# A change to a kernel

A Trainium2 kernel in Tile for eight cores. Each change is traced through the code before it is run; then its result is given, and at the end why.

## The inputs

From the reference program:

~~~python
D_MODEL = 1024
BATCH = 1
SEQ = 256
DEPTH = 2
GRID_W = 64
CTX_LEN = 256
M_HEADS = 4
M_DQK = 128
M_DV = 256
M_CHUNK = 64
M_QK = M_HEADS * M_DQK
M_V = M_HEADS * M_DV
M_GATES = 2 * 2 * M_HEADS
A_HEADS = 8
A_KV_HEADS = 2
A_GROUP = A_HEADS // A_KV_HEADS
A_HD = 128
A_Q = A_HEADS * A_HD
A_KV = A_KV_HEADS * A_HD
Q_BLOCK = 128
ROPE_THETA = 10000.0
C_WIDTH = D_MODEL
CONV_K = 3
D_FF = 4 * D_MODEL
N_MOD = 6
EPS = 1e-6
COL_SIZES = (M_QK, M_QK, M_V, M_V, M_GATES, A_Q, A_KV, A_KV, C_WIDTH, C_WIDTH, C_WIDTH, D_MODEL, D_MODEL, D_MODEL)
IN_COLS = sum(COL_SIZES)
kernel_name = 'hybrid_mlstm_gqa_shortconv_prefix_block'
_drawn_inputs = setup_float32
def setup_float32(seed: int = 0) -> dict:
    key = jax.random.key(0)
    ks = jax.random.split(key, 24)
    nrm = jax.random.normal
    f32 = jnp.float32
    ib = 0.1 * nrm(ks[8], (DEPTH, 2, 1, M_HEADS), f32)
    fb = 3.0 + jnp.linspace(0.0, 3.0, M_HEADS, dtype=f32)[None, None, None, :] + 0.1 * nrm(ks[9], (DEPTH, 2, 1, M_HEADS), f32)
    return {
        'x': nrm(ks[0], (BATCH, SEQ, D_MODEL), f32),
        'c': nrm(ks[1], (BATCH, D_MODEL), f32),
        'ctx': nrm(ks[2], (BATCH, CTX_LEN, D_MODEL), f32),
        'c_ctx': nrm(ks[3], (D_MODEL,), f32),
        'w_ada': nrm(ks[4], (DEPTH, D_MODEL, N_MOD * D_MODEL), f32) * (0.5 * D_MODEL ** -0.5),
        'b_ada': 0.02 * nrm(ks[5], (DEPTH, N_MOD * D_MODEL), f32),
        'norm1': 1.0 + 0.05 * nrm(ks[6], (DEPTH, D_MODEL), f32),
        'norm2': 1.0 + 0.05 * nrm(ks[7], (DEPTH, D_MODEL), f32),
        'w_in': nrm(ks[10], (DEPTH, D_MODEL, IN_COLS), f32) * D_MODEL ** -0.5,
        'mlstm_gate_b': jnp.concatenate([ib, fb], axis=2),
        'mlstm_norm': 1.0 + 0.05 * nrm(ks[11], (DEPTH, M_V), f32),
        'q_norm': 1.0 + 0.05 * nrm(ks[12], (DEPTH, A_HD), f32),
        'k_norm': 1.0 + 0.05 * nrm(ks[13], (DEPTH, A_HD), f32),
        'conv_w': nrm(ks[14], (DEPTH, CONV_K, C_WIDTH), f32) * CONV_K ** -0.5,
        'w_proj_m': nrm(ks[15], (DEPTH, M_V, D_MODEL), f32) * M_V ** -0.5,
        'w_proj_a': nrm(ks[16], (DEPTH, A_Q, D_MODEL), f32) * A_Q ** -0.5,
        'w_proj_c': nrm(ks[17], (DEPTH, C_WIDTH, D_MODEL), f32) * C_WIDTH ** -0.5,
        'w_out': nrm(ks[18], (DEPTH, D_MODEL, D_MODEL), f32) * D_MODEL ** -0.5,
        'w_up': nrm(ks[19], (DEPTH, D_MODEL, D_FF), f32) * D_MODEL ** -0.5,
        'w_down': nrm(ks[20], (DEPTH, D_FF, D_MODEL), f32) * D_FF ** -0.5,
        'final_norm': 1.0 + 0.05 * nrm(ks[21], (D_MODEL,), f32),
    }
def setup_float32(seed=0):
    import zlib
    import numpy as np
    out = dict(_drawn_inputs(seed))
    spreads = {}
    factors = {'mlstm_norm': 8.0, 'q_norm': 8.0, 'k_norm': 8.0}
    for name, (base, spread) in spreads.items():
        noise = np.random.default_rng([zlib.crc32(name.encode()), seed]).standard_normal(out[name].shape)
        drawn = base * np.exp(spread * noise) if base else spread * noise
        out[name] = __import__('jax').numpy.asarray(drawn.astype(out[name].dtype))
    for name, factor in factors.items():
        out[name] = (out[name] * factor).astype(out[name].dtype)
    return out
def setup_inputs():
    return {k: jnp.asarray(v).astype(jnp.bfloat16) for k, v in setup_float32(0).items()}
~~~

## The kernel

This version passes the check below. Parts that the changes do not touch are left out, as marked.

~~~python
import numpy as np
import concourse.bass as bass
from concourse import mybir
BF = mybir.dt.bfloat16
F32 = mybir.dt.float32
AF = mybir.ActivationFunctionType
OP = mybir.AluOpType
AX = mybir.AxisListType
EPS = 1e-6
COL = dict(mq=0, mk=512, mv=1024, mo=2048, mg=3072, aq=3088, ak=4112, av=4368,
           u=4624, gb=5648, gc=6672, ga=7696, gB=8720, gC=9744)
GROUPS = [list(range(8))]
NEG = -1.0e30
def input_shard_spec():
    return {}
def _tables():
    pos = np.arange(256)
    inv = 10000.0 ** (-np.arange(32, dtype=np.float32) / 32.0)
    ang = np.stack([pos // 64, pos % 64], -1).astype(np.float32)[:, :, None] * inv.astype(np.float32)
    cs, sn = np.cos(ang), np.sin(ang)
    cosf = np.stack([cs, cs], 2).reshape(256, 128)
    sinf = np.stack([-sn, sn], 2).reshape(256, 128)
    rope = np.stack([cosf, sinf], 1).reshape(2, 128, 2, 128).transpose(1, 0, 2, 3)
# ... lines 24 to 35 left out
def kernel(tc, ins, outs):
    K(tc, ins, outs).run()
class K:
    def __init__(self, tc, ins, outs):
        self.tc, self.ins, self.outs, self.nc = tc, ins, outs, tc.nc
        self.last_mm = {}
    def mm(self, out, lhsT, rhs, start, stop, key):
        tc, nc = self.tc, self.nc
        i = nc.tensor.matmul(out, lhsT, rhs, start=start, stop=stop)
        self._chain(i, key)
        return i
    def tr(self, out, in_, ident, key):
        i = self.nc.tensor.transpose(out, in_, ident)
        self._chain(i, key)
        return i
    def _chain(self, i, key):
        k = id(key)
        if k in self.last_mm and not getattr(self, "ordered", False):
            self.tc.add_manual_dep(i.ins, self.last_mm[k][0].ins.name, mybir.DependencyInfo(
                mybir.DependencyClass.NoSync, mybir.DependencyReason.DATA), reason="bank order")
        self.last_mm[k] = (i, key)
    def psum(self, dt=F32):
        self.np_ = getattr(self, "np_", 0) + 1
        n = 512 if dt == F32 else 1024
        return self.pp.tile([128, n], dt, name=f"ps{self.np_}", tag="ps")
    def warm(self, n):
        p = self.psum()
        for _ in range(n):
            self.mm(p[:], self.ones[:], self.ones[:].unsqueeze(1).to_broadcast([128, 4, 128]), True, True, p)
    def sb(self, shape, dt, name, tag=None, bufs=None):
        kw = {}
        if bufs:
            kw["bufs"] = bufs
        return self.pool.tile(shape, dt, name=name, tag=tag or name, **kw)
    def keep(self, shape, dt, name):
        d = self.__dict__.setdefault("kept", {})
        if name not in d:
            d[name] = self.sb(shape, dt, name)
        return d[name]
    def rsqrt(self, ms, name):
        y = self.sb(list(ms.shape), F32, name + "y", tag="nwy", bufs=2)
        self.nc.gpsimd.tensor_scalar(y[:], ms, EPS, None, op0=OP.add)
        self.nc.gpsimd.tensor_tensor(y[:], y[:], self.mhalf[:].to_broadcast(list(ms.shape)), op=OP.pow)
        return y
    def rsqrt_act(self, src, shape, scale, name):
        x = self.sb(shape, F32, name + "l", tag="lnx", bufs=2)
        y = self.sb(shape, F32, name + "e", tag="lny", bufs=2)
        self.nc.scalar.activation(x[:], src, AF.Sqrt, bias=self.eps[:, 0:1], scale=scale)
        self.nc.vector.reciprocal(y[:], x[:])
        return y
    def act_table(self, f, dep=None):
        d = self.sb([128, 1], F32, "tdum", bufs=2)
        self.nc.scalar.activation(d[:], self.eps[:] if dep is None else dep, f, scale=0.0, bias=self.eps[:, 0:1])
    def run(self):
        tc, nc, ins = self.tc, self.nc, self.ins
        self.pid = pid = nc.partition_id()
        self.head = pid // 2
        self.half = pid % 2
        with tc.tile_pool(name="sb", bufs=1) as self.pool, \
                tc.tile_pool(name="w", bufs=1) as self.wp, \
                tc.tile_pool(name="ps", bufs=8, space=bass.MemoryType.PSUM) as self.pp:
            self.body()
    def after(self, inst, dep):
        self.tc.add_manual_dep(inst.ins, dep.ins.name, mybir.DependencyInfo(
            mybir.DependencyClass.Sync, mybir.DependencyReason.DATA), reason="DMA queue order")
    def ld(self, out, in_, gate=None):
        i = self.nc.sync.dma_start(out=out, in_=in_)
        if gate is not None:
            self.after(i, gate)
        return i
    def load_win(self, l, names, gate=None):
        nc, ins, wp, pid = self.nc, self.ins, self.wp, self.pid
        w = ins["w_in"]
        W = self.W
        def src(c0, off, n):
            return w[l, :, bass.ds(off + c0, n)].rearrange("(k p) c -> p k c", p=128)
        for nm in names:
            n = dict(mg=16, mv=256, mo=256, at=384).get(nm, 128)
            W[nm] = wp.tile([128, 8, n], BF, name=f"w{nm}{l}", tag="w" + nm)
            if nm == "mg":
                self.ld(W[nm][:], w[l, :, 3072:3088].rearrange("(k p) c -> p k c", p=128), gate)
            elif nm == "at":
                kv = (pid // 4) * 128
                for j, (sn, off) in enumerate((("aq", pid * 128), ("ak", kv), ("av", kv))):
                    self.ld(W["at"][:, :, j * 128:(j + 1) * 128], src(COL[sn], off, 128), gate)
            elif nm[0] == "m":
                self.ld(W[nm][:], src(COL[nm], self.head * n, n), gate)
            else:
                self.ld(W[nm][:], src(COL[nm], pid * 128, 128), gate)
    def load_post(self, l, names, gate=None):
        nc, ins, wp, pid = self.nc, self.ins, self.wp, self.pid
        W = self.W
        for nm in names:
            if nm[0] == "p":
                W[nm] = wp.tile([128, 8, 128], BF, name=f"w{nm}{l}", tag="w" + nm)
                src = ins["w_proj_" + nm[1]][l, :, bass.ds(pid * 128, 128)].rearrange("(k p) c -> p k c", p=128)
            elif nm == "out":
                W[nm] = wp.tile([128, 8, 1024], BF, name=f"wout{l}", tag="wout")
                for h in range(2):
                    self.ld(W[nm][:, 4 * h:4 * h + 4, :], ins["w_out"][l, h * 512:(h + 1) * 512, :].rearrange("(k p) c -> p k c", p=128), gate[h] if type(gate) is tuple else gate)
                continue
            elif nm == "up":
                W[nm] = wp.tile([128, 8, 512], BF, name=f"wup{l}", tag="wup")
                src = ins["w_up"][l, :, bass.ds(pid * 512, 512)].rearrange("(k p) c -> p k c", p=128)
            else:
                W[nm] = wp.tile([128, 4, 1024], BF, name=f"wdown{l}", tag="wdown")
                src = ins["w_down"][l, bass.ds(pid * 512, 512), :].rearrange("(j p) c -> p j c", p=128)
            self.ld(W[nm][:], src, gate)
    def load_ada(self, l, c0, n, parts, gate=None):
        o = 0
        for t in parts:
            m = t.shape[2]
            self.ld(t, self.ins["w_ada"][l, :, bass.ds(self.pid * n + (c0 + o), m)].rearrange("(k p) c -> p k c", p=128), gate)
            o += m
    def mods(self, parts, bias, dst):
        n = sum(t.shape[2] for t in parts) // 128
        pm = self.psum()
        i = 0
        for t in parts:
            for u in range(t.shape[2] // 128):
                for k in range(8):
                    self.mm(pm[:, i * 2:i * 2 + 2], t[:, k, u * 128:(u + 1) * 128], self.sc[:, k, :], k == 0, k == 7, pm)
                i += 1
        m = self.sb([128, n, 2], F32, f"mods{n}")
        self.last = self.nc.vector.tensor_tensor(m[:], pm[:, 0:2 * n].rearrange("p (a b) -> p a b", b=2), bias.unsqueeze(2).to_broadcast([128, n, 2]), op=OP.add)
        self.bcast(dst, m[:], "R p a b -> S p R a b")
        return m
    def body(self):
# ... lines 164 to 167 left out
        self.W = {}
        ENG = mybir.EngineType
# ... lines 170 to 172 left out
        adaA = self.wp.tile([128, 8, 256], BF, name="adaA", tag="wmo")
# ... lines 174 to 187 left out
        self.rope = sb([128, 2, 2, 128], F32, "rope")
# ... lines 189 to 193 left out
        with tc.manual_schedule(engines={ENG.PE, ENG.Activation, ENG.DVE, ENG.SP, ENG.Pool}):
# ... lines 195 to 208 left out
            with tc.collective(replica_groups=GROUPS, shared_outs=[self.modA[:]], sems=1) as cc:
# ... lines 210 to 246 left out
                D = sb([128, 2, 4, 128], BF, "D", tag="GS")
# ... lines 248 to 288 left out
        G = sb([128, 8, 2], F32, "G00")
# ... lines 290 to 297 left out
        self.gb = sb([128, 2], F32, "gb")
# ... lines 299 to 317 left out
        with tc.manual_schedule(engines={ENG.PE, ENG.Pool}):
# ... lines 319 to 321 left out
            adaB = self.wp.tile([128, 8, 512], BF, name="adaB", tag="wup")
            self.load_ada(0, 2048, 512, [adaB[:]])
            with tc.collective(replica_groups=GROUPS, shared_outs=[B0[nm][:] for nm in ("yc", "ya", "ym")] + [self.modB0[:]], sems=4) as cc:
                self.cc, self.sem_i = cc, 0
                W1 = {}
                def swap(f):
                    W0, self.W = self.W, W1
                    f()
                    self.W = W0
                def late():
                    late_setup()
                    self.load_post(0, ("out",), self.last_tm)
                def modb0():
                    self.mods([adaB[:]], self.cols[:, 18:22], self.modB0)
                    self.make_G(0, 1)
                    self.load_post(0, ("up", "down"))
                self.load_post(0, ("pc", "pa", "pm"))
                for _ in self.mixers(0, B0, {"late": late, "mod": modb0}):
                    pass
        with tc.manual_schedule(engines={ENG.PE, ENG.Pool, ENG.DVE, ENG.Activation}):
            B0.update(C0 := self.ybufs(0))
            B1 = {"xn1_%d" % s: sb([128, 8, 256], BF, f"xn1_{s}_1", tag=f"X{s}") for s in range(2)}
            with tc.collective(replica_groups=GROUPS, shared_outs=[t[:] for t in C0.values()] + [t[:] for t in B1.values()] + [self.modB1[:]], sems=11) as cc:
                self.cc, self.sem_i = cc, 0
                self.act_table(AF.Sqrt, self.th[:, 2, 0:1])
                shift_rows, s1, s2, stat2, up, down, fin = self.post(0, B0)
                xn = [None, None]
                swap(lambda: self.load_win(1, ("at", "u"), self.last_th))
                s1()
                shift_rows(0)
                s2(0)
                s2(1)
                stat2(0)
                shift_rows(1)
                stat2(1)
                self.gains(1)
                self.warm(2)
                ada1 = [self.wp.tile([128, 8, c], BF, name=f"ada1{t}", tag=t) for t, c in (("wmo", 256), ("wgC", 128), ("wgB", 128), ("wga", 128), ("wmq", 128))]
                parts = [t[:] for t in ada1]
                self.load_ada(1, 0, 768, parts, self.last_r2)
                swap(lambda: self.load_win(1, ("gc", "gb", "mk", "mg")))
                up(0)
                up(1, (0,))
                down(0)
                self.mods(parts, self.cols[:, 22:28], self.modB1)
                self.make_G(1, 0)
                self.make_G(1, 1)
                swap(lambda: self.load_win(1, ("mq", "mv", "mo")))
                up(1, (1,))
                xn[0] = fin(0)
                def n0():
                    self.norm_ag(0, xn[0], 1, 0, 32, B1["xn1_0"])
                down(1, {1: n0})
                self.warm(3)
                swap(lambda: self.load_win(1, ("gC", "gB", "ga"), self.last_xn))
                xn0 = self.last_xn
                def ctx():
                    xn[1] = fin(1)
                def ctx2():
                    self.norm_ag(1, xn[1], 1, 0, 32, B1["xn1_1"])
                    swap(lambda: self.load_post(1, ("out",), (xn0, self.last_xn)))
                self.W = W1
                self.xres = xn
                l1 = self.mixers(1, B1, {"ctx": ctx, "ctx2": ctx2})
                next(l1)
            for nm in ("yc", "ya", "ym"):
                B1[nm] = sb([128, 8, 256], BF, f"{nm}1", tag=nm)
            with tc.collective(replica_groups=GROUPS, shared_outs=[B1[nm][:] for nm in ("yc", "ya", "ym")], sems=3) as cc:
                self.cc, self.sem_i = cc, 0
                next(l1, None)
            B1.update(C1 := self.ybufs(1))
            with tc.collective(replica_groups=GROUPS, shared_outs=[t[:] for t in C1.values()], sems=8) as cc:
                self.cc, self.sem_i = cc, 0
                self.act_table(AF.Sqrt, self.th[:, 2, 0:1])
                shift_rows, s1, s2, stat2, up, down, fin = self.post(1, B1)
                xf = [None, None]
                s1()
                shift_rows(0)
                s2(0)
                s2(1)
                stat2(0)
                shift_rows(1)
                stat2(1)
                self.warm(2)
                up(0), up(1, (0,)), down(0), up(1, (1,)), down(1)
                for s in range(2):
                    xf[s] = fin(s)
            fin = [sb([128, 8, 128], BF, f"fin{s}", tag=("yc", "ya")[s]) for s in range(2)]
            rr = [sb([128, 8, 16], F32, f"rr{s}") for s in range(2)]
            with tc.collective(replica_groups=GROUPS, shared_outs=[f[:] for f in fin + rr], sems=4) as cc:
                self.cc, self.sem_i = cc, 0
# ... lines 413 to 431 left out
    def ybufs(self, l):
        sb = self.sb
        T = 256 if l == 0 else 128
        B = {}
# ... lines 436 to 441 left out
    def bcast(self, dst, src, pat, kind="repeat"):
        return self.bcast_ap(dst[:], dst, src, pat, kind)
    def bcast_ap(self, dst_ap, dst, src, pat, kind="repeat"):
        cc = self.cc
        s = cc.sems[self.sem_i]
        self.sem_i += 1
        inc = cc.remote_dma_broadcast_einops(dst_ap, src, remote_sem=s, **{kind: pat})
        cc.wait_inc(s, inc, acquire=[dst_ap])
# ... lines 450 to 457 left out
    def make_G(self, l, which):
        j = 0 if which == 0 else 3
        g0 = (28 if which == 0 else 44) + l * 8
        G = self.sb([128, 8, 2], F32, f"G{l}{which}")
        gc = self.cols[:, g0:g0 + 8].unsqueeze(2).to_broadcast([128, 8, 2])
        if l == 0:
            self.nc.vector.scalar_tensor_tensor(G[:], self.modcol(l, j + 1), 1.0, gc, op0=OP.add, op1=OP.mult)
        else:
            self.nc.gpsimd.tensor_scalar(G[:], self.modcol(l, j + 1), 1.0, None, op0=OP.add)
            self.nc.gpsimd.tensor_tensor(G[:], G[:], gc, op=OP.mult)
        self.G[l, which] = G
# ... lines 469 to 475 left out
    def stat(self, x, t):
        return self.rsqrt_act(self.sumsq(x, t)[:, 0:t], [128, t], 1.0 / 1024, "st")
    def norm_ag(self, s, x, l, which, t, dst, ms=None):
        nc, sb = self.nc, self.sb
        ms = s if ms is None else ms
        bc = lambda ap: ap[:, :, ms:ms + 1].to_broadcast([128, 8, t])
        xg = sb([128, 8, 32], F32, "nxg", tag="mg0", bufs=2)
        nc.gpsimd.tensor_tensor(xg[:, :, 0:t], x[:], bc(self.G[l, which][:]), op=OP.mult)
        r = self.stat(x, t)
        nc.vector.tensor_tensor(xg[:, :, 0:t], xg[:, :, 0:t], r[:].unsqueeze(1).to_broadcast([128, 8, t]), op=OP.mult)
        xb = sb([128, 8, t], BF, "nxb", tag=f"nxb{t}", bufs=2)
        self.last_xn = nc.vector.tensor_tensor(xb[:], xg[:, :, 0:t], bc(self.modcol(l, 0 if which == 0 else 3)), op=OP.add)
        self.bcast_ap(dst[:].rearrange("p k (r t) -> p k r t", r=8), dst, xb[:], "R p k t -> S p k R t")
    def gains(self, l):
        sb, g = self.sb, self.nc.gpsimd
        self.GC = GC = sb([128, 2, 2, 128], F32, "GC")
        self.GS = GS = sb([128, 2, 2, 128], F32, "GS")
        qg = self.qkg[:, l, :, :]
        for i in range(2):
            g.tensor_tensor(GC[:, i], self.rope[:, i, 0, :].unsqueeze(1).to_broadcast([128, 2, 128]), qg, op=OP.mult)
        qgv = qg.rearrange("p j (a h f) -> p (j a) h f", a=2, h=2)
        for i in range(2):
            for h in range(2):
                sv = self.rope[:, i, 1, :].rearrange("p (a h f) -> p a h f", a=2, h=2)[:, :, h, :]
                for j in range(2):
                    g.tensor_tensor(GS[:, i, j].rearrange("p (a h f) -> p a h f", a=2, h=2)[:, :, h, :], sv, qgv[:, 2 * j:2 * j + 2, 1 - h, :], op=OP.mult)
    def mixers(self, l, B, hooks):
        nc, tc, sb, psum, W, mm = self.nc, self.tc, self.sb, self.psum, self.W, self.mm
        full = l == 0
        ns = 2 if full else 1
# ... lines 506 to 508 left out
        v, a_, g = nc.vector, nc.scalar, nc.gpsimd
        v2 = lambda ap: ap.rearrange("p (s t) -> p s t", s=2)
        st = {}
        xo = sb([128, 8, 2, 128], BF, f"xo{l}", tag="xo")
        SI = sb([128, 2, 512], F32, f"rSI{l}", tag="rSI")
        SP, IT = SI[:, 0, :], SI[:, 1, :]
        kT = sb([128, 512], BF, "kT")
        qT = sb([128, 2, 128], BF, "qT")
        VA = self.keep([128, 4, 257], BF, "VA")
        wgx = self.keep([128, 8, 128], BF, "wgx")
        ssq = sb([128, 8], F32, "ssq")
        if l == 0:
            v.memset(wgx[:], 0.0)
            g.memset(VA[:, :, 256:257], 1.0)
        g.memset(SI[:], 0.0)
        if not full:
            g.memset(ssq[:], 1.0)
        def own():
            self.last_xo = v.tensor_copy(xo[:, :, 0, :], xl[:, :, bass.ds(self.half * 128, 128)])
            if full:
                v.tensor_copy(xo[:, :, 1, :], xc[:, :, bass.ds(self.half * 128, 128)])
        def gates(i):
            if "wg" not in st:
                st["wg"] = 1
                wv = W["mg"][:].rearrange("p k (d t h) -> p k t d h", d=2, t=2)
                v.tensor_copy(wgx[:].rearrange("p k (t d m) -> p k t d m", t=2, d=2)[:, :, :, :, 0:1], wv[:, :, :, :, bass.ds(self.head, 1)])
            pg = st["pg", i] = psum()
            for k in range(8):
                mm(pg[:, 0:256], wgx[:, k, :], seg[i][:, k, :], k == 0, k == 7, pg)
        def gates_act(*segs):
            for i in segs:
                pg, o = st["pg", i], i * 256
                a_.activation(SP[0:1, o:o + 256], pg[64:65, 0:256], AF.Softplus, bias=self.ngb[64:65, l:l + 1], scale=-1.0)
                a_.activation(SP[32:33, o:o + 256], pg[96:97, 0:256][:, ::-1], AF.Softplus, bias=self.ngb[96:97, l:l + 1], scale=-1.0)
            for i in segs:
                pg, o = st["pg", i], i * 256
                a_.activation(IT[0:1, o:o + 256], pg[0:1, 0:256], AF.Identity, bias=self.gb[0:1, l:l + 1])
                a_.activation(IT[32:33, o:o + 256], pg[32:33, 0:256][:, ::-1], AF.Identity, bias=self.gb[32:33, l:l + 1])
        def chain():
            self.act_table(AF.Exp, SP[:, 0:1])
            with tc.high_priority():
                NB = sb([128, 512], F32, "rNB")
                v.tensor_tensor_scan(NB[:], self.onef[:].to_broadcast([128, 512]), SP[:], 0.0, op0=OP.mult, op1=OP.add)
                A = sb([128, 512], F32, "rA")
                v.tensor_tensor(A[:], IT[:], NB[:], op=OP.add)
            Q = sb([128, 2, 512], F32, f"rQ{l}", tag="rQ")
            with tc.high_priority():
                TA = self.TA
# ... lines 557 to 561 left out
            OWN = self.keep([128, 2, 2, 128], F32, "rOWN")
            if l == 0:
                g.memset(OWN[:], 0.0)
            def pick(e, q):
                q4 = Q[:, q, :].rearrange("p (s t) -> p s t", s=2)
                e.tensor_copy(OWN[0:1, q], q4[0:1, :, bass.ds(self.half * 128, 128)])
                e.tensor_copy(OWN[32:33, q, :, ::-1], q4[32:33, :, bass.ds((1 - self.half) * 128, 128)])
# ... lines 569 to 576 left out
            st.update(OWN=OWN)
        def split_rows(c0):
            A, TA, c1 = st["A"], self.TA, c0 + 256
            a_.copy(TA[0:1, c0:c1], A[0:1, c0:c1])
            a_.copy(TA[32:33, c0:c1], A[32:33, c0:c1][:, ::-1])
            g.tensor_tensor(TA[64:65, c0:c1], A[0:1, c0:c1], TA[0:1, c0:c1], op=OP.subtract)
            g.tensor_tensor(TA[96:97, c0:c1], A[32:33, c0:c1][:, ::-1], TA[32:33, c0:c1], op=OP.subtract)
        def chain_lat():
            NB = st["NB"] = sb([128, 512], F32, "rNB")
            A = st["A"] = sb([128, 512], F32, "rA")
            Q = sb([128, 2, 512], F32, "rQ1", tag="rQ")
            OWN = st["OWN"] = self.keep([128, 2, 2, 128], F32, "rOWN")
            r = slice(0, 33)
            v.tensor_tensor_scan(NB[r, 256:512], self.onef[r].to_broadcast([33, 256]), SP[r, 256:512], 0.0, op0=OP.mult, op1=OP.add)
            v.tensor_tensor(A[r, 256:512], IT[r, 256:512], NB[r, 256:512], op=OP.add)
            v.tensor_tensor_scan(Q[r, 0, 256:512], A[r, 256:512], A[r, 256:512], NEG, op0=OP.max, op1=OP.max)
            for q, src in ((0, Q[:, 0, 256:512]), (1, NB[:, 256:512])):
                v.tensor_copy(OWN[0:1, q, 1, :], src[0:1, bass.ds(self.half * 128, 128)])
                v.tensor_copy(OWN[32:33, q, 1, ::-1], src[32:33, bass.ds((1 - self.half) * 128, 128)])
            split_rows(256)
        def chain_ctx():
            NB, A, OWN = st["NB"], st["A"], st["OWN"]
            r = slice(0, 33)
            mc = sb([128, 2], F32, "mc")
            v.tensor_tensor_scan(NB[r, 0:256], self.onef[r].to_broadcast([33, 256]), SP[r, 0:256], 0.0, op0=OP.mult, op1=OP.add)
            v.scalar_tensor_tensor(A[r, 0:256], NB[r, 0:256], NB[r, 255:256], IT[r, 0:256], op0=OP.subtract, op1=OP.add)
            v.tensor_reduce(mc[r, 0:1], A[r, 0:256], axis=AX.X, op=OP.max)
            g.tensor_scalar(mc[r, 1:2], NB[r, 255:256], -1.0, None, op0=OP.mult)
            split_rows(0)
            v.tensor_scalar(OWN[r, 0, 1, :], OWN[r, 0, 1, :], mc[r, 0:1], mc[r, 1:2], op0=OP.max, op1=OP.max)
            v.tensor_copy(self.TM[r, 1, :], OWN[r, 0, 1, :])
            self.last_tm = v.tensor_tensor(self.TM[64:97, 1, :], OWN[r, 0, 1, :], self.TM[r, 1, :], op=OP.subtract)
            v.tensor_tensor(OWN[r, 1, 1, :], OWN[r, 1, 1, :], OWN[r, 0, 1, :], op=OP.subtract)
        def mk(i):
            pk = psum()
            for k in range(8):
                mm(pk[:, 0:256], W["mk"][:, k, :], seg[i][:, k, :], k == 0, k == 7, pk)
            a_.copy(kT[:, i * 256:(i + 1) * 256], pk[:, 0:256])
        def mq():
            pq = psum()
            for k in range(8):
                mm(pq[:, 0:128 * ns], W["mq"][:, k, :], xo[:, k, 0:ns, :], k == 0, k == 7, pq)
            a_.activation(qT[:, 0:ns, :], pq[:, 0:128 * ns].rearrange("p (s t) -> p s t", t=128), AF.Copy, scale=128.0 ** -0.5)
        def mv(i):
            pv = psum()
            for j in range(2):
                for k in range(8):
                    mm(pv[:, j * 256:(j + 1) * 256], seg[i][:, k, j * 128:(j + 1) * 128], W["mv"][:, k, :], k == 0, k == 7, pv)
            a_.copy(VA[:, 2 * i:2 * i + 2, 0:256], pv[:].rearrange("p (j c) -> p j c", j=2))
        QK = sb([128, 4, 2, 128], BF, "QK")
        vA = sb([128, 4, 128], BF, "vA")
        qkT = sb([128, 2, 4, 128], BF, "qkT")
        def at(s):
            junk = sb([128, 128], F32, "junk")
            pa = []
            c0 = 0 if (full or s == 0) else 128
            for j in range(2):
                i = 2 * s + j
                p = psum()
                for k in range(8):
                    mm(p[:, c0:384], (xl, xc)[s][:, k, j * 128:(j + 1) * 128], W["at"][:, k, c0:384], k == 0, k == 7, p)
                pa.append(p)
                if c0 == 0:
                    a_.activation(junk[:], p[:, 0:128], AF.Square, scale=128.0 ** -0.5, accum_out=ssq[:, 2 * i:2 * i + 1])
                a_.activation(junk[:], p[:, 128:256], AF.Square, scale=128.0 ** -0.5, accum_out=ssq[:, 2 * i + 1:2 * i + 2])
                a_.copy(vA[:, i, :], p[:, 256:384])
            ra = self.rsqrt(ssq[:, 4 * s:4 * s + 4], "ra")
            qg = self.qkg[:, l, :, :]
            if s == 0:
                XN = st["XN"] = sb([128, 2, 2, 128], F32, "XN")
            for j2 in range(2):
                for j in range(c0 // 128, 2):
                    src, r = pa[j2][:, j * 128:(j + 1) * 128], ra[:, 2 * j2 + j:2 * j2 + j + 1]
                    if s == 0:
                        v.tensor_scalar(XN[:, j2, j, :], src, r, None, op0=OP.mult)
                    else:
                        v.scalar_tensor_tensor(QK[:, 2 + j2, j, :], src, r, qg[:, j, :], op0=OP.mult, op1=OP.mult)
        def rope():
            XN = st["XN"]
            XA = sb([128, 2, 2, 128], F32, "XA")
            XB = sb([128, 2, 2, 128], F32, "XB")
            f = lambda ap: ap.rearrange("p a b (x h f) -> p (a b x) h f", x=2, h=2)
            g.tensor_tensor(f(XB[:])[:, :, 0, :], f(XN[:])[:, :, 1, :], f(self.GS[:])[:, :, 0, :], op=OP.mult)
            (v if full else g).tensor_tensor(f(XB[:])[:, :, 1, :], f(XN[:])[:, :, 0, :], f(self.GS[:])[:, :, 1, :], op=OP.mult)
            v.tensor_tensor(XA[:], XN[:], self.GC[:], op=OP.mult)
            v.tensor_tensor(QK[:, 0:2], XA[:], XB[:], op=OP.add)
        def at_t():
            pt = psum(BF)
            for i in range(4):
                for j in range(2):
                    if j == 0 and not full and i >= 2:
                        continue
                    self.tr(pt[:, (j * 4 + i) * 128:(j * 4 + i + 1) * 128], QK[:, i, j, :], self.ident[:], pt)
            nq = 4 if full else 2
            v.tensor_copy(qkT[:, 0, 0:nq, :], pt[:, 0:128 * nq].rearrange("p (i t) -> p i t", t=128))
            a_.copy(qkT[:, 1], pt[:, 512:1024].rearrange("p (i t) -> p i t", t=128))
        def conv_mm():
            pgc, pu, pgb = psum(), psum(), psum()
            for nm, p in (("gc", pgc), ("u", pu), ("gb", pgb)):
                for i in range(ns):
                    for k in range(8):
                        mm(p[:, i * 256:(i + 1) * 256], W[nm][:, k, :], (xl, xc)[i][:, k, :], k == 0, k == 7, p)
            sv2 = lambda p: p[:, 0:n].rearrange("p (s t) -> p s t", t=256)
            gcs = sb([128, 2, 256], F32, "gcs")
            a_.copy(gcs[:, 0:ns, :], sv2(pgc))
            cu = self.keep([128, 2, 258], F32, "cu")
            if l == 0:
                g.memset(cu[:], 0.0)
            v.tensor_tensor(cu[:, 0:ns, 1:257], sv2(pu), gcs[:, 0:ns, :], op=OP.mult)
            cw = lambda kk: self.cols[:, 68 + 3 * l + kk:69 + 3 * l + kk]
            ct = sb([128, 2, 256], F32, "ctmp")
            a_.activation(ct[:, 0:ns, :], cu[:, 0:ns, 1:257], AF.Copy, scale=cw(1))
            v.scalar_tensor_tensor(ct[:, 0:ns, :], cu[:, 0:ns, 0:256], cw(0), ct[:, 0:ns, :], op0=OP.mult, op1=OP.add)
            v.scalar_tensor_tensor(ct[:, 0:ns, :], cu[:, 0:ns, 2:258], cw(2), ct[:, 0:ns, :], op0=OP.mult, op1=OP.add)
            yc = sb([128, 512], BF, "yc_s")
            v.tensor_tensor(yc[:, 0:n].rearrange("p (s t) -> p s t", t=256), ct[:, 0:ns, :], sv2(pgb), op=OP.mult)
            st["yc"] = yc
        def conv_out():
            self.bcast(B["yc"], st["yc"][:, 0:n], "R p f -> S p R f")
        sc = 128.0 ** -0.5
        P = sb([128, 4, 512], BF, f"P{l}", tag="P")
        mx = sb([128, 4], F32, "mx")
        den = sb([128, 4], F32, "den")
        def scores(*tiles):
            kTf = qkT[:, 1].rearrange("p i t -> p (i t)")
            for i in tiles:
                s0, nk = (0, 512) if i < 2 else (256, 256)
                p = psum()
                pv_ = p[:, 0:nk]
                mm(pv_, qkT[:, 0, i, :], kTf[:, s0:s0 + nk], True, True, p)
                v.tensor_reduce(mx[:, i:i + 1], pv_, axis=AX.X, op=OP.max)
                v.tensor_scalar(mx[:, i:i + 1], mx[:, i:i + 1], -sc, None, op0=OP.mult)
                a_.activation(P[:, i, 0:nk], pv_, AF.Exp, bias=mx[:, i:i + 1], scale=sc, accum_out=den[:, i:i + 1])
                v.reciprocal(den[:, i:i + 1], den[:, i:i + 1])
                v.tensor_scalar(P[:, i, 0:nk], P[:, i, 0:nk], den[:, i:i + 1], None, op0=OP.mult)
        PT = sb([128, 4, 256], BF, "PT")
        PTc = sb([128, 2, 256], BF, "PTc")
        def p_t():
            p = psum(BF)
            for i in range(2):
                for kt in range(4):
                    self.tr(p[:, kt * 256 + i * 128:kt * 256 + (i + 1) * 128], P[:, i, kt * 128:(kt + 1) * 128], self.ident[:], p)
            v.tensor_copy(PT[:].rearrange("p k q -> p (k q)"), p[:])
            if full:
                p = psum(BF)
                for i in range(2):
                    for kt in range(2):
                        self.tr(p[:, kt * 256 + i * 128:kt * 256 + (i + 1) * 128], P[:, 2 + i, kt * 128:(kt + 1) * 128], self.ident[:], p)
                a_.copy(PTc[:].rearrange("p k q -> p (k q)"), p[:, 0:512])
        def pv_mm():
            py = psum()
            for kt in range(4):
                mm(py[:, 0:256], vA[:, kt, :], PT[:, kt, :], kt == 0, kt == 3, py)
            if full:
                for kt in range(2):
                    mm(py[:, 256:512], vA[:, 2 + kt, :], PTc[:, kt, :], kt == 0, kt == 1, py)
            ya = sb([128, 512], BF, "ya_s")
            a_.copy(ya[:, 0:n], py[:, 0:n])
            self.bcast(B["ya"], ya[:, 0:n], "R p f -> S p R f")
        og = sb([128, 2, 256], F32, "og")
        def mo():
            po = psum()
            for i in range(ns):
                for k in range(8):
                    mm(po[:, i * 256:(i + 1) * 256], xo[:, k, i, :], W["mo"][:, k, :], k == 0, k == 7, po)
            a_.activation(og[:, 0:ns, :], po[:, 0:n].rearrange("p (s t) -> p s t", t=256), AF.Tanh, scale=0.5)
            g.tensor_scalar(og[:, 0:ns, :], og[:, 0:ns, :], 0.5, 0.5, op0=OP.mult, op1=OP.add)
            g.tensor_tensor(og[:, 0:ns, :], og[:, 0:ns, :], self.mgain[:, l:l + 1, :].to_broadcast([128, ns, 256]), op=OP.mult)
        flo = sb([128, 2, 2], F32, "flo")
        def columns():
            pc = psum()
            OWN = st["OWN"]
            for d in range(2):
                for i in range(ns):
                    mm(pc[:, d * 2 + i:d * 2 + i + 1], OWN[:, 1, 1 - i, :], self.sel[:, d:d + 1], True, True, pc)
            a_.activation(flo[:, :, 0:ns], pc[:, 0:4].rearrange("p (d s) -> p d s", d=2)[:, :, 0:ns], AF.Exp)
        def s_mm():
            pS = psum()
            if full:
                pS2 = psum()
                mm(pS[:, 0:256], kT[:, 0:128], qT[:, ::-1, :], True, True, pS)
                mm(pS[:, 256:512], kT[:, 128:256], qT[:], True, True, pS)
                mm(pS2[:, 0:128], kT[:, 256:384], qT[:, 0, :], True, True, pS2)
                mm(pS2[:, 128:256], kT[:, 384:512], qT[:, 0, :], True, True, pS2)
                st["S"] = ((pS, 512), (pS2, 256))
            else:
                for i in range(4):
                    mm(pS[:, i * 128:(i + 1) * 128], kT[:, i * 128:(i + 1) * 128], qT[:, 0, :], True, True, pS)
                st["S"] = ((pS, 512),)
        E = [sb([128, 768], BF, f"E{d}") for d in range(2)]
        def weights(d):
            TA, TM = self.TA, self.TM
            on = self.nsel[:, d, :]
            pR = psum()
            def blk(p, c0, w, i):
                mm(p[:, c0:c0 + w], TA[:, i * 128:(i + 1) * 128], self.selb[:, d:d + 1].to_broadcast([128, w]), False, False, p)
            if full:
                mm(pR[:, 0:256], on, TM[:], True, False, pR)
                blk(pR, 0, 256, 0)
                mm(pR[:, 0:128], self.ident[:], self.mask[:, d, 0, :], False, True, pR)
                mm(pR[:, 256:512], on, TM[:, ::-1, :], True, False, pR)
                blk(pR, 256, 256, 1)
                mm(pR[:, 384:512], self.ident[:], self.mask[:, d, 1, :], False, True, pR)
                pR2 = psum()
                mm(pR2[:, 0:256], on, TM[:, 1:2, :].to_broadcast([128, 2, 128]), True, False, pR2)
                blk(pR2, 0, 128, 2)
                blk(pR2, 128, 128, 3)
                mm(pR2[:, 0:256], self.ident[:], self.mask[:, d, :, :], False, True, pR2)
                R = (pR, pR2)
            else:
                mm(pR[:], on, TM[:, 1:2, :].to_broadcast([128, 4, 128]), True, False, pR)
                for i in range(4):
                    blk(pR, i * 128, 128, i)
                mm(pR[:, 256:512], self.ident[:], self.mask[:, d, :, :], False, True, pR)
                R = (pR,)
            c = 0
            for (S, w), p in zip(st["S"], R):
                a_.activation(E[d][:, c:c + w], p[:, 0:w], AF.Exp)
                v.tensor_tensor(E[d][:, c:c + w], S[:, 0:w], E[d][:, c:c + w], op=OP.mult)
                c += w
        dn = sb([128, 2, 2], F32, "dn")
        HM = sb([128, 2, 256], F32, "HM")
        hs = sb([128, 2], F32, "hs")
        YM = sb([128, 2, 256], BF, "YM")
        num = {}
        def num_mm(d, s):
            p = psum()
            if s == 0:
                bl = ((128, 0), (256, 1), (512, 2), (640, 3)) if full else ((0, 0), (128, 1), (256, 2), (384, 3))
            else:
                bl = ((0, 0), (384, 1))
            for b, (c0, i) in enumerate(bl):
                mm(p[:, 0:257], E[d][:, c0:c0 + 128], VA[:, i, :], b == 0, b == len(bl) - 1, p)
            num[d, s] = p
        def combine():
            for s in range(ns):
                for d in range(2):
                    v.tensor_copy(dn[:, s, d:d + 1], num[d, s][:, 256:257])
            dd = dn[:, 0:ns, :]
            v.scalar_tensor_tensor(dd, dd, -1.0, dd, op0=OP.mult, op1=OP.max)
            v.tensor_tensor(dd, dd, flo[:, :, 0:ns].rearrange("p d s -> p s d"), op=OP.max)
            v.reciprocal(dd, dd)
            for s in range(ns):
                a_.activation(HM[:, s, :], num[0, s][:, 0:256], AF.Copy, scale=dn[:, s, 0:1])
                v.scalar_tensor_tensor(HM[:, s, :], num[1, s][:, 0:256], dn[:, s, 1:2], HM[:, s, :], op0=OP.mult, op1=OP.add)
                hj = sb([128, 256], F32, "hj")
                a_.activation(hj[:], HM[:, s, :], AF.Square, scale=0.0625, accum_out=hs[:, s:s + 1])
            rh = self.rsqrt(hs[:, 0:ns], "rh")
            for s in range(ns):
                v.scalar_tensor_tensor(YM[:, s, :], HM[:, s, :], rh[:, s:s + 1], og[:, s, :], op0=OP.mult, op1=OP.mult)
        def ym_out():
            pt = psum(BF)
            for s in range(ns):
                for dv in range(2):
                    c0 = (dv * ns + s) * 128
                    self.tr(pt[:, c0:c0 + 128], YM[:, s, dv * 128:(dv + 1) * 128], self.ident[:], pt)
            yms = sb([128, 512], BF, "ym_s")
            self.last_ym = a_.copy(yms[:, 0:n], pt[:, 0:n])
            self.bcast(B["ym"], yms[:, 0:n], "R p f -> S p R f")
        self.th = sb([128, 3, 512], F32, "th")
        def branch(b):
            nm = ("gC", "gB", "ga")[b]
            p = psum()
            for i in range(ns):
                for k in range(8):
                    mm(p[:, i * 256:(i + 1) * 256], W[nm][:, k, :], (xl, xc)[i][:, k, :], k == 0, k == 7, p)
            self.last_th = a_.activation(self.th[:, b, 0:n], p[:, 0:n], AF.Tanh, scale=0.5)
        hook = lambda nm: hooks.get(nm, lambda: None)()
        if full:
            gates(0), gates(1)
            gates_act(0, 1)
            own()
            chain()
            self.gains(0)
            mk(0), mk(1), mq()
            mv(0), mv(1)
            at(0)
            rope()
            s_mm(), weights(0), weights(1), columns()
            at(1)
            hook("late")
            conv_mm(), conv_out()
# ... lines 859 to 861 left out
            num_mm(0, 1), num_mm(1, 1)
            scores(0, 1)
            mo()
            scores(2, 3)
            combine()
            branch(0)
            p_t()
            pv_mm()
            ym_out()
            branch(1)
            branch(2)
        else:
            own()
            conv_mm()
            hooks["ctx"]()
            gates(1)
            mk(1)
            hooks["ctx2"]()
            self.act_table(AF.Softplus, kT[:, 256:257])
            gates_act(1)
            chain_lat()
            mq()
            at(0)
            yield
            conv_out()
            gates(0)
            gates_act(0)
            self.act_table(AF.Exp, SP[:, 0:1])
            chain_ctx()
            self.load_post(1, ("pc", "pa", "pm", "up", "down"), self.last_tm)
            at(1)
            mk(0)
            rope()
            mv(1)
            s_mm(), weights(0), weights(1), columns()
            at_t()
            mv(0)
            scores(0, 1)
            num_mm(0, 0), num_mm(1, 0)
            mo()
            combine()
            branch(0)
            p_t()
            pv_mm()
            branch(1)
            ym_out()
            branch(2)
    def post(self, l, B):
        nc, sb, psum, W, mm = self.nc, self.sb, self.psum, self.W, self.mm
        v, a_, g = nc.vector, nc.scalar, nc.gpsimd
        full = l == 0
        T = 256 if full else 128
        t = T // 8
        def cols(ap, s):
            if full:
                return ap[:, s * 256:(s + 1) * 256]
            return ap.rearrange("p (r q t) -> p r q t", r=8, q=2)[:, :, s, :]
        def ymk(s, h, dv):
            if full:
                y = B["ym"][:].rearrange("p r (v s t) -> p r v s t", v=2, s=2)
                return y[:, 2 * h:2 * h + 2, dv, s, :]
            y = B["ym"][:].rearrange("p r (v a q t) -> p r v a q t", v=2, a=4, q=2)
            return y[:, 2 * h:2 * h + 2, dv, :, s, :]
# ... lines 925 to 955 left out
        def prep(gate):
            self.after(g.tensor_copy(spad[:, :, 0:65:64], self.modcol(l, 3)), gate)
            g.tensor_tensor(gG[:], self.modcol(l, 2), self.G[l, 1][:], op=OP.mult)
            for s in range(2):
                xG[s] = sb([128, 8, t], F32, f"xG{s}", tag=("rNB", "rA")[s])
                g.tensor_tensor(xG[s][:], xold(s), bc(self.G[l, 1][:], s), op=OP.mult)
        def shift_rows(h):
            p = psum()
            for k in range(8):
                mm(p[0:65, 0:256], spad[:, k, :], W["up"][:, k, h * 256:(h + 1) * 256], k == 0, k == 7, p)
            a_.copy(brow[0:65, h * 256:(h + 1) * 256], p[0:65, 0:256])
# ... lines 967 to 989 left out
        def stat2(s):
            ps = self.sumsq(newx[s], t)
            sr = sb([128, t], BF, "srow", bufs=2)
            a_.activation(sr[:], ps[:, 0:t], AF.Sqrt, bias=self.eps[:, 0:1], scale=1.0 / 1024)
            self.bcast(B["sr%d" % s], sr[:], "R p t -> S p R t")
            y = sb([128, t], F32, "r2", bufs=2)
            v.tensor_scalar(y[:], ps[:, 0:t], 1.0 / 1024, EPS, op0=OP.mult, op1=OP.add)
            self.last_r2 = v.reciprocal(y[:], y[:])
            gr[s] = grt[:, s]
            g.tensor_tensor(gr[s], y[:].unsqueeze(1).to_broadcast([128, 8, t]), bc(self.modcol(l, 5), s), op=OP.mult)
        hh = {}
        def up(s, half=(0, 1)):
            if 0 in half:
                hh[s] = sb([128, 4, 256], BF, f"hh{s}", tag=("XA", "XB")[s])
            h = hh[s]
            for jj in half:
                p = psum()
                for j2 in range(2):
                    j = jj * 2 + j2
                    for k in range(8):
                        mm(p[:, j2 * T:(j2 + 1) * T], W["up"][:, k, j * 128:(j + 1) * 128], B["xn2_%d" % s][:, k, :], j2 == 0 and k == 0, False, p)
                for j2 in range(2):
                    j, b0 = jj * 2 + j2, 64 * ms(s)
                    mm(p[:, j2 * T:(j2 + 1) * T], brow[b0:b0 + 1, j * 128:(j + 1) * 128], B["sr%d" % s][b0:b0 + 1].rearrange("p r t -> p (r t)"), False, j2 == 1, p)
                rl = sb([128, 512], F32, f"rl{jj}", tag=("XN", "QK")[jj])
                a_.activation(rl[:, 0:2 * T], p[:, 0:2 * T], AF.Relu)
                self.last_h = v.tensor_tensor(h[:, jj * 2:jj * 2 + 2, 0:T], p[:, 0:2 * T].rearrange("p (j t) -> p j t", j=2),
                                rl[:, 0:2 * T].rearrange("p (j t) -> p j t", j=2), op=OP.mult)
        def down(s, mid=None):
            self.partial(s, lambda ct: [(W["down"][:, j, ct * 128:(ct + 1) * 128], hh[s][:, j, 0:T]) for j in range(4)], B["rb%d" % s], T, mid)
        def fin(s):
            p = psum()
            r = B["rb%d" % s]
            for k in range(8):
                mm(p[:, 0:T], self.ident[:], r[:, k].rearrange("p c t -> p (c t)"), k == 0, k == 7, p)
            xn = sb([128, 8, t], F32, f"xf{s}_{l}", tag=f"xres{s}")
            v.tensor_tensor(xn[:], p[:, 0:T].rearrange("p (c t) -> p c t", c=8), gr[s], op=OP.mult)
            v.tensor_tensor(xn[:], xn[:], newx[s][:], op=OP.add)
            return xn
        return shift_rows, stage1, stage2, stat2, up, down, fin
    def partial(self, s, f, dst, T, mid=None):
        nc, sb, psum, mm = self.nc, self.sb, self.psum, self.mm
        snd = sb([128, 8, 256], BF, "snd", bufs=2)
# ... lines 1033 to 1046 left out
~~~

## The check

Each version is built for the chip and then run in the instruction-level simulator with its race detector on. The run must end, and the outputs must be finite and agree with the reference within bounds. A version can fail by a data race, a semaphore race, a deadlock, NaN or inf, wrong values, a read of memory that it has not written, or a refusal by the build. The simulator fills memory that was never written with NaN and refuses most reads of bytes that still belong to an earlier tile. Tile gives a tile its slot at its first write; tiles of one tag take their slots in the order in which the code first writes them, while other ready work may be reordered; a deadlock over slots is found when the kernel is built.

## Change 1, to the kernel above

~~~diff
--- before.py
+++ after.py
@@ -346,40 +346,39 @@
                 self.act_table(AF.Sqrt, self.th[:, 2, 0:1])
                 shift_rows, s1, s2, stat2, up, down, fin = self.post(0, B0)
                 xn = [None, None]
-                swap(lambda: self.load_win(1, ("at", "u"), self.last_th))
                 s1()
+                swap(lambda: self.load_win(1, ("at",), self.last_mb))
                 shift_rows(0)
                 s2(0)
                 s2(1)
+                shift_rows(1)
                 stat2(0)
-                shift_rows(1)
+                up(0, (0,))
                 stat2(1)
-                self.gains(1)
-                self.warm(2)
                 ada1 = [self.wp.tile([128, 8, c], BF, name=f"ada1{t}", tag=t) for t, c in (("wmo", 256), ("wgC", 128), ("wgB", 128), ("wga", 128), ("wmq", 128))]
                 parts = [t[:] for t in ada1]
                 self.load_ada(1, 0, 768, parts, self.last_r2)
-                swap(lambda: self.load_win(1, ("gc", "gb", "mk", "mg")))
-                up(0)
+                swap(lambda: self.load_win(1, ("gc", "u", "gb", "mg")))
+                up(0, (1,))
+                self.gains(1)
                 up(1, (0,))
                 down(0)
                 self.mods(parts, self.cols[:, 22:28], self.modB1)
                 self.make_G(1, 0)
                 self.make_G(1, 1)
-                swap(lambda: self.load_win(1, ("mq", "mv", "mo")))
+                swap(lambda: self.load_win(1, ("mk", "mq", "mv")))
                 up(1, (1,))
                 xn[0] = fin(0)
                 def n0():
                     self.norm_ag(0, xn[0], 1, 0, 32, B1["xn1_0"])
                 down(1, {1: n0})
                 self.warm(3)
-                swap(lambda: self.load_win(1, ("gC", "gB", "ga"), self.last_xn))
-                xn0 = self.last_xn
+                swap(lambda: self.load_win(1, ("mo", "gC", "gB", "ga"), self.last_snd))
                 def ctx():
                     xn[1] = fin(1)
                 def ctx2():
                     self.norm_ag(1, xn[1], 1, 0, 32, B1["xn1_1"])
-                    swap(lambda: self.load_post(1, ("out",), (xn0, self.last_xn)))
+                    swap(lambda: self.load_post(1, ("pc", "pa", "pm", "up"), self.last_xn))
                 self.W = W1
                 self.xres = xn
                 l1 = self.mixers(1, B1, {"ctx": ctx, "ctx2": ctx2})
@@ -399,11 +398,11 @@
                 shift_rows(0)
                 s2(0)
                 s2(1)
+                shift_rows(1)
                 stat2(0)
-                shift_rows(1)
+                up(0, (0,))
                 stat2(1)
-                self.warm(2)
-                up(0), up(1, (0,)), down(0), up(1, (1,)), down(1)
+                up(0, (1,)), up(1, (0,)), down(0), up(1, (1,)), down(1)
                 for s in range(2):
                     xf[s] = fin(s)
             fin = [sb([128, 8, 128], BF, f"fin{s}", tag=("yc", "ya")[s]) for s in range(2)]
@@ -527,11 +526,10 @@
             self.last_xo = v.tensor_copy(xo[:, :, 0, :], xl[:, :, bass.ds(self.half * 128, 128)])
             if full:
                 v.tensor_copy(xo[:, :, 1, :], xc[:, :, bass.ds(self.half * 128, 128)])
+        def gate_w():
+            wv = W["mg"][:].rearrange("p k (d t h) -> p k t d h", d=2, t=2)
+            v.tensor_copy(wgx[:].rearrange("p k (t d m) -> p k t d m", t=2, d=2)[:, :, :, :, 0:1], wv[:, :, :, :, bass.ds(self.head, 1)])
         def gates(i):
-            if "wg" not in st:
-                st["wg"] = 1
-                wv = W["mg"][:].rearrange("p k (d t h) -> p k t d h", d=2, t=2)
-                v.tensor_copy(wgx[:].rearrange("p k (t d m) -> p k t d m", t=2, d=2)[:, :, :, :, 0:1], wv[:, :, :, :, bass.ds(self.head, 1)])
             pg = st["pg", i] = psum()
             for k in range(8):
                 mm(pg[:, 0:256], wgx[:, k, :], seg[i][:, k, :], k == 0, k == 7, pg)
@@ -626,7 +624,7 @@
         QK = sb([128, 4, 2, 128], BF, "QK")
         vA = sb([128, 4, 128], BF, "vA")
         qkT = sb([128, 2, 4, 128], BF, "qkT")
-        def at(s):
+        def at(s, xn=True):
             junk = sb([128, 128], F32, "junk")
             pa = []
             c0 = 0 if (full or s == 0) else 128
@@ -641,6 +639,11 @@
                 a_.activation(junk[:], p[:, 128:256], AF.Square, scale=128.0 ** -0.5, accum_out=ssq[:, 2 * i + 1:2 * i + 2])
                 a_.copy(vA[:, i, :], p[:, 256:384])
             ra = self.rsqrt(ssq[:, 4 * s:4 * s + 4], "ra")
+            st["at", s] = pa, ra, c0
+            if xn:
+                at_xn(s)
+        def at_xn(s):
+            pa, ra, c0 = st["at", s]
             qg = self.qkg[:, l, :, :]
             if s == 0:
                 XN = st["XN"] = sb([128, 2, 2, 128], F32, "XN")
@@ -699,14 +702,20 @@
         den = sb([128, 4], F32, "den")
         def scores(*tiles):
             kTf = qkT[:, 1].rearrange("p i t -> p (i t)")
+            sp = {}
             for i in tiles:
                 s0, nk = (0, 512) if i < 2 else (256, 256)
                 p = psum()
                 pv_ = p[:, 0:nk]
                 mm(pv_, qkT[:, 0, i, :], kTf[:, s0:s0 + nk], True, True, p)
                 v.tensor_reduce(mx[:, i:i + 1], pv_, axis=AX.X, op=OP.max)
+                sp[i] = pv_, nk
+            for i in tiles:
                 v.tensor_scalar(mx[:, i:i + 1], mx[:, i:i + 1], -sc, None, op0=OP.mult)
+                pv_, nk = sp[i]
                 a_.activation(P[:, i, 0:nk], pv_, AF.Exp, bias=mx[:, i:i + 1], scale=sc, accum_out=den[:, i:i + 1])
+            for i in tiles:
+                pv_, nk = sp[i]
                 v.reciprocal(den[:, i:i + 1], den[:, i:i + 1])
                 v.tensor_scalar(P[:, i, 0:nk], P[:, i, 0:nk], den[:, i:i + 1], None, op0=OP.mult)
         PT = sb([128, 4, 256], BF, "PT")
@@ -716,7 +725,9 @@
             for i in range(2):
                 for kt in range(4):
                     self.tr(p[:, kt * 256 + i * 128:kt * 256 + (i + 1) * 128], P[:, i, kt * 128:(kt + 1) * 128], self.ident[:], p)
-            v.tensor_copy(PT[:].rearrange("p k q -> p (k q)"), p[:])
+            PTf = PT[:].rearrange("p k q -> p (k q)")
+            v.tensor_copy(PTf[:, 0:512], p[:, 0:512])
+            a_.copy(PTf[:, 512:1024], p[:, 512:1024])
             if full:
                 p = psum(BF)
                 for i in range(2):
@@ -811,10 +822,11 @@
         def combine():
             for s in range(ns):
                 for d in range(2):
-                    v.tensor_copy(dn[:, s, d:d + 1], num[d, s][:, 256:257])
+                    v.tensor_scalar(dn[:, s, d:d + 1], num[d, s][:, 256:257], flo[:, d, s:s + 1], None, op0=OP.max)
+            for s in range(ns):
+                for d in range(2):
+                    v.scalar_tensor_tensor(dn[:, s, d:d + 1], num[d, s][:, 256:257], -1.0, dn[:, s, d:d + 1], op0=OP.mult, op1=OP.max)
             dd = dn[:, 0:ns, :]
-            v.scalar_tensor_tensor(dd, dd, -1.0, dd, op0=OP.mult, op1=OP.max)
-            v.tensor_tensor(dd, dd, flo[:, :, 0:ns].rearrange("p d s -> p s d"), op=OP.max)
             v.reciprocal(dd, dd)
             for s in range(ns):
                 a_.activation(HM[:, s, :], num[0, s][:, 0:256], AF.Copy, scale=dn[:, s, 0:1])
@@ -843,6 +855,7 @@
             self.last_th = a_.activation(self.th[:, b, 0:n], p[:, 0:n], AF.Tanh, scale=0.5)
         hook = lambda nm: hooks.get(nm, lambda: None)()
         if full:
+            gate_w()
             gates(0), gates(1)
             gates_act(0, 1)
             own()
@@ -872,6 +885,7 @@
             branch(2)
         else:
             own()
+            gate_w()
             conv_mm()
             hooks["ctx"]()
             gates(1)
@@ -881,30 +895,34 @@
             gates_act(1)
             chain_lat()
             mq()
-            at(0)
+            at(0, False)
             yield
             conv_out()
             gates(0)
             gates_act(0)
             self.act_table(AF.Exp, SP[:, 0:1])
             chain_ctx()
-            self.load_post(1, ("pc", "pa", "pm", "up", "down"), self.last_tm)
+            self.load_post(1, ("out",), self.last_tm)
+            at_xn(0)
+            rope()
             at(1)
             mk(0)
-            rope()
             mv(1)
-            s_mm(), weights(0), weights(1), columns()
             at_t()
+            s_mm()
+            weights(0)
+            scores(0, 1)
+            weights(1), columns()
             mv(0)
-            scores(0, 1)
             num_mm(0, 0), num_mm(1, 0)
+            p_t()
+            combine()
             mo()
-            combine()
+            pv_mm()
             branch(0)
-            p_t()
-            pv_mm()
             branch(1)
             ym_out()
+            self.load_post(1, ("down",), self.last_ym)
             branch(2)
     def post(self, l, B):
         nc, sb, psum, W, mm = self.nc, self.sb, self.psum, self.W, self.mm
~~~

### Trace

1. The diff, hunk by hunk.
- Layer-0 post block: the `at` load moves after `s1()` with gate `self.last_mb`; `u` joins the later `gc`, `gb`, `mg` load; `mk` and `mo` loads move later; `shift_rows(1)` goes ahead of `stat2(0)`; `up(0)` is split; `gains(1)` moves; `warm(2)` is dropped; `ctx2` now loads `pc, pa, pm, up` instead of `out`. Tags `wat`, `wu`, `wmk`, `wmo`, `wpc`, `wpa`, `wpm`, `wup`.
- Layer-1 post block: the same split of `up(0)`, one `warm(2)` dropped.
- `gates`: the copy into `wgx` becomes `gate_w()`.
- `at`: the scaling part becomes `at_xn(s)`, passing `pa`, `ra`, `c0` through `st`.
- `scores`: one loop becomes three over `sp`; two PSUM tiles are live together.
- `p_t`: the copy out of PSUM is split between VectorE and ScalarE.
- `combine`: `dn` is formed from PSUM with `flo` as a per-partition scalar.
- Layer-0 order: `gate_w()` added before `gates(0)`.
- Layer-1 order: `gate_w()`, `at(0, False)`, `at_xn(0)`, `rope`, `at_t`, `scores`, `p_t`, `combine`, `mo`, `pv_mm` are reordered; `out` and `down` loads move.

2. Weight loads. Does layer 1 still receive every weight under its name? `at`; then `gc, u, gb, mg`; then `mk, mq, mv`; then `mo, gC, gB, ga`. That is all twelve names that the layer-1 mixers read, and all are in `W1` through `swap`. For post: `pc, pa, pm, up` in `ctx2`, `out` after `chain_ctx()`, `down` after `ym_out()`. By `ctx2`, `self.W = W1` already holds, so `swap` saves and restores `W1`. `load_post` with a plain gate takes `else gate` for both halves of `out`.

3. Tag reuse. `wmo`, `wgC`, `wgB`, `wga` and `wmq` hold the `ada1` parts until `self.mods(parts, ...)`; the loads of `mq`, `mo`, `gC`, `gB` and `ga` are all written after that call. `wup` for layer 1 follows the layer-0 `up(1, (1,))`. No load is written before the last reader of the tile it replaces, among printed lines. The setters of `self.last_mb` and `self.last_snd` are not printed; stage1 and partial are partly left out, so nothing is concluded from those names.

4. The split `up(0)`. `up(0, (0,))` reads `brow[b0:b0+1, j*128:...]` for j = 0, 1, columns 0 to 255, written by `shift_rows(0)`. It reads `B["sr0"]`, broadcast by `stat2(0)`, one line above. `up(0, (1,))` takes columns 256 to 511 from `shift_rows(1)`, also earlier, and reuses `hh[0]` set by the first half. Neither `shift_rows` nor `up` consumes `cc.sems`, so `sem_i` still hands the same indices to the `sr0` and `sr1` broadcasts. `last_r2` is set by `stat2(1)` before `load_ada` uses it. This closes.

5. `gate_w`. Is `wgx` ready before each use? In layer 0 it is called before `gates(0)`; in layer 1 it is called before `conv_mm()` and `gates(1)`. The `mg` load is written before either. The copy runs on VectorE and waits for that DMA, which depends on nothing later in VectorE's order. It closes.

6. `at` and `at_xn`. In layer 1, `at(0, False)` leaves two PSUM tiles live over the `yield`. `gates(0)` makes three, and `gates_act(0)` frees one. `at_xn(0)` then frees the pair before `at(1)` takes two more, far below eight. `ra` lives in tag `nwy` with `bufs=2`; the next `rsqrt` is in `at(1)`, after `at_xn(0)` has read the first. `rope()` writes `QK[:, 0:2]`, `at(1)` writes `QK[:, 2:4, 1]`, and `at_t()` follows both, skipping j = 0 for i ≥ 2. Every transposed block has a writer.

7. `scores`. For tiles 0 and 1, columns 0 and 1 of `mx` and `den` stay distinct, and `sp[i]` keeps the right PSUM slice. In layer 1, at `scores(0, 1)` the live tiles are `pS` and two score tiles, three in all. In layer 0 the printed `num_mm` calls and the unprinted ones leave at most four `num` tiles, so six. This closes.

8. `p_t`. The BF16 PSUM tile of 1024 columns is one 2 KiB bank, read now by VectorE and ScalarE. Could the two collide? The Trainium skill, on PSUM, says that even two reads of one bank and quadrant by different engines at once raise an error. Tile's bank tracker serialises a same-bank pair of two engines inside one tensor, so the two reads do not meet. The halves of `PTf`, 0 to 511 and 512 to 1023, cover all of `PT`.

9. `combine` arithmetic. First `dn = max(num, flo)`, then `dn = max(-num, dn)`, which equals max(|num|, flo) as before. `flo[:, d, s:s + 1]` is a [128, 1] scalar written by `columns()`, earlier in both layers. Each instruction has one PSUM tensor input, within the limit that the skill's PSUM page gives for VectorE. Operands are legal.

10. The layer-1 order from `at_t()` to `pv_mm()`: `at_t()`, `s_mm()`, `weights(0)`, `scores(0, 1)`, `weights(1), columns()`, `mv(0)`, `num_mm(0, 0), num_mm(1, 0)`, `p_t()`, `combine()`, `mo()`, `pv_mm()`. `kT` is complete from `mk(1)` and `mk(0)`; `VA` is complete with `mv(0)` before `num_mm`; `P` is complete before `p_t`.

11. What does `combine` read besides `num`, `flo` and `dn`? Its last line is `v.scalar_tensor_tensor(YM[:, s, :], HM[:, s, :], rh[:, s:s + 1], og[:, s, :], op0=OP.mult, op1=OP.mult)`. Who writes `og`? Only `mo()`: `a_.activation(og[:, 0:ns, :], ..., AF.Tanh, scale=0.5)`, followed by two Pool operations. Before the change the order was `mo()` then `combine()`; now it is `combine()` then `mo()`.

12. Could an earlier value of `og` serve? `og = sb([128, 2, 256], F32, "og")` is made inside `mixers`, not by `keep`, so the layer-1 call makes a new tile in tag `og`, one buffer. Layer 0 filled the earlier tile. For s = 0 (the only trip, as `ns` is 1), `og[:, 0, :]` of the new tile has no write when the multiply reads it. The tile has not taken a slot through a first write; its bytes, if any, belong to the layer-0 `og`.

13. Could scheduling put `mo` first? The block is `tc.manual_schedule(engines={ENG.PE, ENG.Pool, ENG.DVE, ENG.Activation})`. Dependencies follow the traced access order: a read traced first and a write traced second give a write-after-read edge, never the read-after-write needed. So the multiply comes before the writes on every schedule.

14. Remaining place: `load_post(1, ("down",), self.last_ym)` follows `ym_out()`, which sets `last_ym` in this layer, and is written before `post(1, B1)` uses `W["down"]`. It closes.

15. Weighing. Steps 2 to 9 and 14 close on printed lines, apart from the two unprinted gate names. The order of `combine()` and `mo()` in layer 1 is certain on every schedule: the output gate `og` is read before its only writer. The forecast is a read of a tile never written, or of bytes still owned by the layer-0 tile. A less likely form is that the builder stops on the same read as a cycle or refusal.

Verdict before the run: it reads memory that it has not written, or goes out of bounds (chance of passing: 3 in 100).

### Result

The version read memory that it had not written, or went out of bounds.

~~~text
concourse.bass_interp.WorkerFailure: Worker process crashed during simulation: 1 (exit code 1), 2 (exit code 1), 3 (exit code 1), 4 (exit code 1), 5 (exit code 1), 6 (exit code 1), 7 (exit code 1), 8 (exit code 1)
Worker 1 raised RuntimeError: Attempt to read data for sbuf tensor og_1627 (id: 211) accessed memory that's potentially conflicting with
- xt1_1238 (line 69, id: 155)
(The other workers' errors are in this exception's `raised`, and on stderr.)
~~~

## Trying a fix

Steps 11 to 13 found this: the layer-1 `combine()` reads `og` before `mo()` writes it. The message's og_1627 (id 211) is that unwritten tile; its bytes belong to xt1_1238 (id 155, line 69), not to the layer-0 `og` that step 12 supposed. `mo()` has to come first.

~~~diff
--- before.py
+++ after.py
@@ -917,6 +917,6 @@
             num_mm(0, 0), num_mm(1, 0)
             p_t()
+            mo()
             combine()
-            mo()
             pv_mm()
             branch(0)
~~~

With `mo()` traced first, its Tanh gives `og` its slot and its two Pool operations precede the multiply, which then waits for them. `p_t()` stays ahead of `combine()`. The PSUM count rises by one, with the two `num` tiles live, far below eight. `W["mo"]` is loaded long before. The remaining risk is a second fault in the moved loads or the left-out setters of their gates; the build has already accepted those. Chance of passing: 90 in 100.

The patched version passed the check.

The run confirms that `mo()` ahead of `combine()` cures the fault: `og` is written before the multiply. The patched version was not run on a chip. It gives up only the change's placing of `combine()` ahead of `mo()`; `p_t()` stays early. By the printed order, placing `mo()` ahead of `p_t()` would also put the writes of `og` first. The change's other hunks passed only together with this swap, so none is proven alone.

## Why change 1 failed

The deciding rule comes from the code's order and the stated check: a read traced before its only write gets no edge that waits for it, and a tile made afresh in each `mixers` call has no slot until that write. Before the change, `mo()` just before `combine()` protected these lines. How `xt1` came to the bytes is not printed; likely it shares the slot.

A chip would be harmed too (not run): the code would multiply by stale bytes instead of layer 1's output gate.

The trace in hindsight. The forecast was right, by the true cause: steps 11 to 13 decide it.

Step 12 is false in "its bytes, if any, belong to the layer-0 `og`", as the message shows. Step 15 repeats it in "bytes still owned by the layer-0 tile". Step 15 is also false in "Steps 2 to 9 and 14 close on printed lines, apart from the two unprinted gate names": step 7 also counted `num` tiles made in "the unprinted ones", and step 5 placed the layer-0 `mg` load, whose call is among the left-out lines.

The patched version passed with only `mo()` moved, so in the simulator the doubts about the gates `last_mb` and `last_snd`, the PSUM count and the split copy in `p_t` are settled.

To carry over. When a change reorders calls to closures that share tiles, list for each moved call every tile it reads and check that the call writing that tile still comes earlier in the same branch.
